# A change to a kernel

A Trainium2 kernel in raw Bass for eight cores. Each change is traced through the code before it is run; then its result is given, and at the end why.

## The inputs

From the reference program:

~~~python
D_MODEL = 1024
BATCH = 1
SEQ = 512
DEPTH = 2
Q_BLOCK = 128
SB_HEADS = 8
SB_HEAD_DIM = 64
MLA_HEADS = 8
MLA_NOPE_DIM = 64
MLA_ROPE_DIM = 32
MLA_V_DIM = 64
MLA_Q_RANK = 768
MLA_KV_RANK = 256
ROPE_THETA = 10000.0
CONV_WIDTH = D_MODEL
CONV_K = 3
D_FF = 2816
LN_EPS = 1e-5
RMS_EPS = 1e-6
DEEPNORM_ALPHA = (2 * DEPTH) ** 0.25
DEEPNORM_BETA = (8 * DEPTH) ** -0.25
N_EVEN = (DEPTH + 1) // 2
N_ODD = DEPTH // 2
SB_WIDTH = SB_HEADS * SB_HEAD_DIM
MLA_WIDTH = MLA_HEADS * MLA_V_DIM
MIX_IN_SPLITS = (SB_WIDTH, 2 * SB_WIDTH, 3 * SB_WIDTH,
                 3 * SB_WIDTH + MLA_Q_RANK, 3 * SB_WIDTH + MLA_Q_RANK + MLA_KV_RANK)
MIX_IN_WIDTH = 3 * SB_WIDTH + MLA_Q_RANK + MLA_KV_RANK + MLA_ROPE_DIM
kernel_name = "hybrid_stickbreak_mla_shortconv_macaron"
_drawn_inputs = setup_inputs
def setup_inputs(seed: int = 0) -> dict:
    key = jax.random.key(seed)
    ks = jax.random.split(key, 16)
    n = lambda k, shape: jax.random.normal(k, shape, jnp.float32)
    mix_out_in = SB_WIDTH + MLA_WIDTH
    return {
        "x": n(ks[0], (BATCH, SEQ, D_MODEL)),
        "ln_g": 1.0 + 0.02 * n(ks[1], (DEPTH, 3, D_MODEL)),
        "ln_b": 0.02 * n(ks[2], (DEPTH, 3, D_MODEL)),
        "ffn_w_gate": _dense(ks[3], (DEPTH, 2, D_MODEL, D_FF), D_MODEL),
        "ffn_w_up": _dense(ks[4], (DEPTH, 2, D_MODEL, D_FF), D_MODEL),
        "ffn_w_down": _dense(ks[5], (DEPTH, 2, D_FF, D_MODEL), D_FF, DEEPNORM_BETA),
        "mix_w_in": _dense(ks[6], (N_EVEN, D_MODEL, MIX_IN_WIDTH), D_MODEL),
        "mla_q_norm_g": 1.0 + 0.02 * n(ks[7], (N_EVEN, MLA_Q_RANK)),
        "mla_w_uq": _dense(ks[8], (N_EVEN, MLA_Q_RANK, MLA_HEADS * (MLA_NOPE_DIM + MLA_ROPE_DIM)), MLA_Q_RANK),
        "mla_kv_norm_g": 1.0 + 0.02 * n(ks[9], (N_EVEN, MLA_KV_RANK)),
        "mla_w_ukv": _dense(ks[10], (N_EVEN, MLA_KV_RANK, MLA_HEADS * (MLA_NOPE_DIM + MLA_V_DIM)), MLA_KV_RANK),
        "mix_w_out": _dense(ks[11], (N_EVEN, mix_out_in, D_MODEL), mix_out_in, DEEPNORM_BETA),
        "conv_w_in": _dense(ks[12], (N_ODD, D_MODEL, 3 * CONV_WIDTH), D_MODEL),
        "conv_w": _dense(ks[13], (N_ODD, CONV_K, CONV_WIDTH), CONV_K),
        "conv_w_out": _dense(ks[14], (N_ODD, CONV_WIDTH, D_MODEL), CONV_WIDTH, DEEPNORM_BETA),
    }
def setup_inputs(seed=0):
    import zlib
    import numpy as np
    out = dict(_drawn_inputs(seed))
    spreads = {}
    factors = {'mla_q_norm_g': 8.0, 'mla_kv_norm_g': 8.0}
    for name, (base, spread) in spreads.items():
        noise = np.random.default_rng([zlib.crc32(name.encode()), seed]).standard_normal(out[name].shape)
        drawn = base * np.exp(spread * noise) if base else spread * noise
        out[name] = __import__('jax').numpy.asarray(drawn.astype(out[name].dtype))
    for name, factor in factors.items():
        out[name] = (out[name] * factor).astype(out[name].dtype)
    return out
~~~

## The kernel

This version passes the check below. Parts that the changes do not touch are left out, as marked.

~~~python
from contextlib import ExitStack
import numpy as np
import concourse.bass as bass
from concourse import mybir
F32 = mybir.dt.float32
F32R = mybir.dt.float32r
ALU = mybir.AluOpType
ACT = mybir.ActivationFunctionType
AX = mybir.AxisListType
CORES = 8
P = 128
S = 512
# ... lines 13 to 15 left out
TT = S // P
# ... lines 17 to 40 left out
GROUP = HEADS // 2
GW = GROUP * R
# ... lines 43 to 96 left out
C_MIXER = C_HALO_FIRST + R + -(P + R) % 8
C_TRI, C_ONES, C_OWN_ROWS, C_REST_COLS, C_TRI_OWN = (C_MIXER + P * n for n in range(5))
# ... lines 99 to 102 left out
C_COLS = C_ROPE + TT * ROPE
# ... lines 104 to 130 left out
POOL_LO = [U_CQ + 3, U_QSB + 1]
def build_trunk(nc, x, stream, ln_g, ln_b, q_norm_g, kv_norm_g, taps_in, consts, out):
    with ExitStack() as ctx:
        at = [16512]
        def place(name, shape, dt, offset=None):
            size = int(np.prod(shape[1:])) * 4
            if offset is None:
                offset = at[0]
                at[0] += size + -size % 32
            return nc.alloc_sbuf_tensor_at(name, shape, dt, offset=offset)
        def sem(name):
            return ctx.enter_context(nc.semaphore(name))
        w_at = at[0]
        w_hi = [place(f"w_hi{s}", [P, UNIT], F32R) for s in range(SLOTS)]
        w_lo = [place(f"w_lo{s}", [P, UNIT], F32R) for s in range(SLOTS)]
        raw_at = at[0]
        raw = [place(f"raw{s}", [P, UNIT], F32) for s in range(SLOTS)]
        a_lo = [place(f"a_lo{s}", [P, 4, K4, P], F32R, raw_at + 4 * UNIT * s) for s in range(SLOTS)]
        left7_hi = [place(f"left7_hi{a}", [P, 7, K4, P], F32R, w_at + 7 * 2048 * a) for a in range(2)]
        sums_at = w_at + 2 * 7 * 2048
        sums = [place(f"sums{a}", [P, 4, K4, P], F32, sums_at + 4 * UNIT * a) for a in range(2)]
        sums_lo = [place(f"sums_lo{a}", [P, 4, K4, P], F32R, sums_at + 4 * UNIT * a) for a in range(2)]
        cst_at = at[0]
        cst = place("cst", [P, C_COLS], F32)
        qg = place("qg", [P, Q_RANK], F32)
        kvg = place("kvg", [P, KV_RANK], F32)
        taps = place("taps", [P, 3, KT], F32)
        gb_at = at[0]
        gb = place("gb", [P, 2, D], F32)
        stats = place("stats", [P, 2, 6], F32)
        mean_var = place("mean_var", [P, 2], F32)
        veps = place("veps", [P, 1], F32)
        rstd = place("rstd", [P, 1], F32)
        half_neg = place("half_neg", [P, 1], F32)
        sq_sum = place("sq_sum", [P, 1 + TT], F32)
        mean_sq = place("mean_sq", [P, 1 + TT], F32)
        rms = place("rms", [P, 1 + TT], F32)
        neg_max = place("neg_max", [P, HEADS], F32)
        p_sum = place("p_sum", [P, HEADS], F32)
        z0 = at[0]
        xT_hi = place("xT_hi", [P, KT, S], F32R)
        xT_lo = place("xT_lo", [P, KT, S], F32R)
        xn = place("xn", [P, TT, D], F32)
        h = place("h", [P, FT, S], F32)
        left_at = at[0]
        h_up = place("h_up", [P, 2, S], F32, left_at)
        more_left_at = left_at + 8448
        tail_at = more_left_at + 4 * UNIT
        KB = 1024
        left_hi = [place(f"left_hi{n}", [P, 2, S], F32R, left_at + at_n) for n, at_n in enumerate((14 * KB, 0))]
        left_lo = [place(f"left_lo{n}", [P, 2, S], F32R, left_at + at_n) for n, at_n in enumerate((18 * KB, 4 * KB))]
        block_at_x = {"B11": z0, "B21": z0 + 8 * KB, "T1": z0 + 16 * KB, "T2": z0 + 24 * KB, "B22": z0 + 32 * KB,
                      "T3": z0 + 40 * KB, "B12": z0 + 84 * KB, "T4": left_at + 4 * KB}
        xb_hi = {b: place(f"{b}_hi", [P, K4, TOK], F32R, o) for b, o in block_at_x.items()}
        xb_lo = {b: place(f"{b}_lo", [P, K4, TOK], F32R, o + 4 * KB) for b, o in block_at_x.items()}
        xb_full = {b: place(f"{b}_full", [P, K4, TOK], F32, block_at_x[b] + 4 * KB) for b in ("T1", "T2", "T3", "T4")}
        xb_full.update({b: place(f"{b}_full", [P, K4, TOK], F32, o) for b, o in (("B11", z0 + 76 * KB),
                                                                              ("B21", z0 + 80 * KB))})
        down0_hi = place("down0_hi", [P, UNIT], F32R, z0)
        down0_lo = place("down0_lo", [P, UNIT], F32R, z0 + 8 * KB)
        spare_at = z0 + 36 * KB
        cq_nat = place("cq_nat", [P, Q_RANK], F32, spare_at)
        qsb_nat = place("qsb_nat", [P, SB_W], F32, spare_at + 3 * KB)
        q_nat = place("q_nat", [P, HEADS, MQ], F32, spare_at + 5 * KB)
        rot = [place(f"rot{n}", [P, HEADS * ROT], F32, spare_at + 8 * KB + 512 * n) for n in range(4)]
        qT_sb = place("qT_sb", [P, GROUP, PW], F32, spare_at + 10 * KB)
        block_at = z0 + 52 * KB
        kT_sb = place("kT_sb", [P, GROUP, S], F32, block_at)
        v_sb = place("v_sb", [P, TT, SB_W], F32, block_at + 8 * KB)
        kT_mla = place("kT_mla", [P, HEADS, S], F32, block_at + 16 * KB)
        v_mla = place("v_mla", [P, TT, SB_W], F32, block_at + 32 * KB)
        qT_mla = place("qT_mla", [P, HEADS, R], F32, spare_at + 12 * KB + 64)
        ckv_nat = place("ckv_nat", [P, TT, CKV], F32, tail_at)
        ckvT_hi = place("ckvT_hi", [P, KVK, S], F32R, gb_at)
        ckvT_lo = place("ckvT_lo", [P, KVK, S], F32R, gb_at + 4 * KB)
        sticks = [place("stick0", [P, TT, GW], F32, tail_at), place("stick1", [P, TT, GW], F32, z0)]
        sbw = [place(f"sbw{g}", [P, TT, GW], F32, z0 + 4224 * (1 + g)) for g in range(2)]
        prob = [place(f"prob{n}", [P, S], F32, at_n) for n, at_n in
                enumerate((tail_at, tail_at + 2 * KB, tail_at + 4 * KB, spare_at + 8 * KB))]
        pT = [place(f"pT{n}", [P, TT, PAIR, R], F32, left_at + 4224 + 2112 * n) for n in range(2)]
        more_at = [z0 + 8 * KB * n for n in range(4)] + [spare_at, spare_at + 8 * KB, more_left_at, cst_at + 4 * C_MIXER]
        xo_hi = place("xo_hi", [P, KT, R], F32R, left_at)
        xo_lo = place("xo_lo", [P, KT, R], F32R, left_at + 2112)
        mixT_hi = place("mixT_hi", [P, KT, R], F32R, left_at)
        mixT_lo = place("mixT_lo", [P, KT, R], F32R, left_at + 2112)
        hT_hi = [place(f"hT_hi{n}", [P, 2, R], F32R, left_at + 4224 + 544 * n) for n in range(2)]
        hT_lo = [place(f"hT_lo{n}", [P, 2, R], F32R, left_at + 5312 + 544 * n) for n in range(2)]
        cqT_hi = place("cqT_hi", [P, QK, R], F32R, left_at + 10624)
        cqT_lo = place("cqT_lo", [P, QK, R], F32R, left_at + 12224)
        h_nat = [place(f"h_nat{n}", [P, CHUNK], F32, tail_at + KB * n) for n in range(2)]
        g_nat = place("g_nat", [P, CHUNK], F32, tail_at + 2 * KB)
        u_nat = place("u_nat", [P, SB_W], F32, tail_at)
        c_nat = place("c_nat", [P, SB_W], F32, tail_at + 2 * KB)
        conv_tap = place("conv_tap", [P, GROUP, OWN], F32, tail_at + 2 * KB)
        b_nat = place("b_nat", [P, SB_W], F32, tail_at + 4 * KB)
        conv_acc = place("conv_acc", [P, GROUP, OWN], F32, tail_at + 6 * KB)
        xo_own = place("xo_own", [P, KT, OWN], F32, left_at)
        mix_own = place("mix_own", [P, KT, OWN], F32, left_at + 4224)
        hT_own = [place(f"hT_own{n}", [P, 2, OWN], F32, left_at + 4224 + 512 * n) for n in range(2)]
        y_high = place("y_high", [P, HALF], F32, tail_at)
        raw += [place(f"raw_block{n}", [P, UNIT], F32, block_at + 8 * KB * n) for n in range(BLOCKS)]
        raw += [place(f"raw_more{n}", [P, UNIT], F32, more_at[n]) for n in range(MORE)]
        raw += [place(f"raw_freed{n}", [P, UNIT], F32, w_at + 8 * KB * (n % 2 * SLOTS + n // 2)) for n in range(2 * SLOTS)]
        ps = ctx.enter_context(nc.psum_tensor("ps", [P, 8, 512], F32))
        ps_flat = ps[:].rearrange("p b n -> p (b n)")
        ident = cst[:, C_IDENT:C_IDENT + P]
        keep = cst[:, C_KEEP:C_KEEP + TT * R].rearrange("p (t q) -> p t q", t=TT)
        penalty = cst[:, C_PEN:C_PEN + TT * R].rearrange("p (t q) -> p t q", t=TT)
        causal = cst[0:R, C_CAUSAL:C_CAUSAL + S]
        rope = cst[:, C_ROPE:C_ROPE + TT * ROPE].rearrange("p (t n) -> p t n", t=TT)
        halo_first = cst[0:R, C_HALO_FIRST:C_HALO_FIRST + R]
        x_in = [sem(f"x_in{t}") for t in range(TT)]
        ident_in = sem("ident_in")
        consts_in = sem("consts_in")
        gains_in = sem("gains_in")
        first_in = [sem(f"first_in{n}") for n in range(2)]
        raw_full = [sem(f"raw_full{s}") for s in range(RAW_SLOTS)]
        gb_full = sem("gb_full")
        out_stored = sem("out_stored")
        w_hi_done = sem("w_hi_done")
        w_lo_done = sem("w_lo_done")
        pool_lo_done = sem("pool_lo_done")
        unit_done = sem("unit_done")
        y_done = sem("y_done")
        a_hi_done = sem("a_hi_done")
        a_lo_done = sem("a_lo_done")
        sums_ready = sem("sums_ready")
        product_done = sem("product_done")
        part_kept = sem("part_kept")
        corner_done = sem("corner_done")
        xb_hi_done = sem("xb_hi_done")
        xb_copied = sem("xb_copied")
        xb_ready = sem("xb_ready")
        t_made = sem("t_made")
        turned = sem("turned")
        xT_hi_done = sem("xT_hi_done")
        xT_ready = sem("xT_ready")
        var_ready = sem("var_ready")
        rstd_ready = sem("rstd_ready")
        x_done = sem("x_done")
        pool_ready = sem("pool_ready")
        dve_step = sem("dve_step")
        act_step = sem("act_step")
        silu_done = sem("silu_done")
        h_done = sem("h_done")
        left_hi_done = sem("left_hi_done")
        left_ready = sem("left_ready")
        cq_squared = sem("cq_squared")
        ckv_squared = sem("ckv_squared")
        mean_ready = sem("mean_ready")
        rms_ready = sem("rms_ready")
        cq_ready = sem("cq_ready")
        cq_turned = sem("cq_turned")
        cqT_hi_done = sem("cqT_hi_done")
        cqT_ready = sem("cqT_ready")
        qsb_copied = sem("qsb_copied")
        qsb_turned = sem("qsb_turned")
        q_cleared = sem("q_cleared")
        qsb_ready = sem("qsb_ready")
        ckv_ready = sem("ckv_ready")
        ckv_turned = sem("ckv_turned")
        ckvT_hi_done = sem("ckvT_hi_done")
        ckvT_ready = sem("ckvT_ready")
        kr_placed = sem("kr_placed")
        qn_copied = sem("qn_copied")
        qr_ready = sem("qr_ready")
        q_turned = sem("q_turned")
        qT_ready = sem("qT_ready")
        ksb_done = sem("ksb_done")
        ksb_act = sem("ksb_act")
        ksb_dve = sem("ksb_dve")
        vsb_done = sem("vsb_done")
        vsb_act = sem("vsb_act")
        vsb_dve = sem("vsb_dve")
        kn_done = sem("kn_done")
        kn_act = sem("kn_act")
        kn_dve = sem("kn_dve")
        mv_done = sem("mv_done")
        mv_act = sem("mv_act")
        mv_dve = sem("mv_dve")
# ... lines 311 to 316 stand in the diff
        sb_pv_done = sem("sb_pv_done")
        s_done = sem("s_done")
        max_ready = sem("max_ready")
        exp_done = sem("exp_done")
        p_ready = sem("p_ready")
        p_turned = sem("p_turned")
        pT_copied = sem("pT_copied")
        mla_pv_done = sem("mla_pv_done")
        mix_hi_done = sem("mix_hi_done")
        mix_ready = sem("mix_ready")
        g_done = sem("g_done")
        ho_done = sem("ho_done")
        ho_turned = sem("ho_turned")
        hT_hi_done = sem("hT_hi_done")
        hT_ready = sem("hT_ready")
        c_copied = sem("c_copied")
        b_copied = sem("b_copied")
        u_done = sem("u_done")
        ub_turned = sem("ub_turned")
        y_high_copied = sem("y_high_copied")
        def done(u):
            if u in STAGE_LAST:
                n = STAGE_LAST.index(u)
                return y_done, 2 * TT + 2 * n
            return unit_done, u + 1 - sum(last < u for last in STAGE_LAST)
        def lo_done(u):
            if u in POOL_LO:
                return pool_lo_done, POOL_LO.index(u) + 1
            return w_lo_done, u + 1 - sum(v < u for v in POOL_LO)
        def split_places(u):
            return (down0_hi, down0_lo) if u == U_DOWN else (w_hi[u % SLOTS], w_lo[u % SLOTS])
        def blocks4(u):
            return raw[RAW_SLOT[u]][:].rearrange("p (b k n) -> p b k n", b=4, k=K4)
        def tile_of(u, f):
            return h[:, u + f, :] if u % 2 == 0 else h_up[:, f, :]
        def words(u, parts):
            if u == U_DOWN:
                return [w[:].rearrange("p (k n) -> p k n", k=parts) for w in (down0_hi, down0_lo)]
            return [w[u % SLOTS][:, 0:WIDTH[u]].rearrange("p (k n) -> p k n", k=parts) for w in (w_hi, w_lo)]
        OWN_FFNS = (U_FFN2, U_FFN3, U_FFN4)
        Y_BANKS = {1: (2, 3), 2: (4, 5), 3: (4, 5), 4: (4, 5), 5: (4, 5)}
        TURN_BANK = 6
        SPARE_BANK = 0
        UKV_BANKS = (2, 3)
        KSB_BANKS, VSB_BANKS = (3, 7, 4, 5), (4, 5)
        MLA_S_BANKS, MLA_T_BANKS, MLA_PV_BANKS = (0, 1), (6, 7), (2, 3)
        SB_PV_BANKS = (0, 1)
        CONV_TURN_BANKS = ((3, 6), (7, 0))
        ROWS = {1: R, 2: R, 3: R, 4: OWN, 5: OWN}
        block = ctx.enter_context(nc.Block())
        @block.sync
        def _(sp):
            room = {U_OUT: done(U_UQ + 2), U_OUT + 1: (q_turned, 1), U_OUT + 3: (s_done, GROUP),
                    U_FFN2 + 3: (s_done, HEADS), U_FFN2 + 4: (mla_pv_done, GROUP), U_FFN2 + 5: done(U_VSB + 1),
                    U_FFN2 + 6: done(U_VSB + 1), U_FFN2 + 9: (z_done, 2), U_FFN2 + 10: (z_done, 2),
                    U_FFN2 + 12: (logw_ready, 2), U_FFN2 + 13: (sb_pv_done, 2), U_FFN2 + 14: (sb_pv_done, 2),
                    U_FFN2 + 15: (sb_pv_done, 2)}
            def load_unit(u):
                s = RAW_SLOT[u]
                before = [v for v in range(u) if RAW_SLOT[v] == s]
                if before:
                    sp.wait_ge(*(lo_done(before[-1]) if U_DOWN <= before[-1] < U_COUT else done(before[-1])))
                elif s >= FREED0:
                    sp.wait_ge(*done(split_last((s - FREED0) // 2)))
                elif U_BLOCKS <= u < U_BLOCKS + BLOCKS:
                    sp.wait_ge(left_ready, 2 * (u - U_BLOCKS) + 3)
                if u in room:
                    sp.wait_ge(*room[u])
                sp.dma_start(raw[s][:, 0:WIDTH[u]], stream[u, :, 0:WIDTH[u]]).then_inc(raw_full[s], 16)
            def load_x(t):
                sp.dma_start(xn[:, t, :], x[t * P:(t + 1) * P, :]).then_inc(x_in[t], 16)
            sp.dma_start(ident, consts[:, C_IDENT:C_IDENT + P]).then_inc(ident_in, 16)
            for half, (cut, part) in enumerate(zip(FIRST_CUTS, first_in)):
                for t in (2 * half, 2 * half + 1):
                    load_x(t)
                sp.dma_start(raw[0][:, cut], stream[0, :, cut]).then_inc(part, 16)
            load_unit(1)
            load_unit(2)
            sp.dma_start(cst[:, P:C_COLS], consts[:, P:C_COLS]).then_inc(consts_in, 16)
# ... lines 396 to 408 left out
        def _(pe):
# ... lines 410 to 419 left out
            def wait_raw(u, parts):
                pe.wait_ge(raw_full[RAW_SLOT[u]], 16 * RAW_FILL[u])
                return raw[RAW_SLOT[u]][:].rearrange("p (k n) -> p k n", k=parts)
# ... lines 423 to 515 left out
            for u in range(U_DOWN, U_CQ - 2):
# ... lines 517 to 521 left out
                for n, (t, half) in enumerate(order):
# ... lines 523 to 662 left out
                if n == 1:
                    pe.wait_ge(ksb_dve, 1)
                for i in range(TT):
                    mm = pe.transpose(ps[:, MLA_T_BANKS[n % 2], i * R:(i + 1) * R],
                                      prob[n % 4][0:R, i * P:(i + 1) * P], ident[0:R, 0:R])
                mm.then_inc(p_turned, 1)
            def mla_mix(m):
                pe.wait_ge(pT_copied, PAIR * (m + 1))
                if m == 0:
                    pe.wait_ge(mv_act, 2)
                    pe.wait_ge(mv_dve, 2)
                for i in range(TT):
                    mm = pe.matmul(ps[:, MLA_PV_BANKS[m // PAIR], m % PAIR * PW:(m % PAIR + 1) * PW], v_mla[:, i, m * P:(m + 1) * P],
                                   pT[m % 2][:, i, :, :], start=i == 0, stop=i == TT - 1)
                mm.then_inc(mla_pv_done, 1)
            wait_unit(U_KSB)
            keys(0, 0)
            pe.wait_ge(ckv_ready, TT + 1)
            for t in range(TT):
                cut = slice(t * P, (t + 1) * P)
                for k in range(KVK):
                    pe.transpose(ps[:, 4 + k, cut], ckv_nat[:, t, k * P:(k + 1) * P], ident)
                mm = pe.transpose(ps[0:MQ, 6, cut], ckv_nat[:, t, CKV - MQ:CKV], ident)
            mm.then_inc(ckv_turned, 1)
            wait_unit(U_KSB + 1)
            keys(0, 1)
            keys(1, 0)
            keys(1, 1)
            pe.wait_ge(qn_copied, 1)
            pe.wait_ge(qr_ready, 1)
            for n in range(HEADS):
                mm = pe.transpose(ps[0:MQ, n // GROUP, (n % GROUP) * R:(n % GROUP + 1) * R], q_nat[0:R, n, :],
                                  ident[0:R, 0:R])
            mm.then_inc(q_turned, 1)
            pe.wait_ge(qsb_ready, 2)
            pe.wait_ge(ksb_act, 1)
            pe.wait_ge(ckvT_ready, 1)
            wait_unit(U_UKV)
            for m in range(GROUP):
                latent_keys(m)
            keys(2, 0)
            mla_scores(0)
            mla_scores(1)
            keys(2, 1)
            mla_scores(2)
            keys(3, 0)
            mla_scores(3)
            mla_turn(0)
            keys(3, 1)
            mla_turn(1)
            mla_scores(4)
            latent_values(0)
            latent_values(1)
            mla_turn(2)
            mla_scores(5)
            latent_values(2)
            latent_values(3)
            mla_turn(3)
            mla_scores(6)
            wait_unit(U_VSB)
            values(0, 0)
            mla_mix(0)
            mla_turn(4)
            mla_scores(7)
            wait_unit(U_VSB + 1)
            values(0, 1)
            mla_mix(1)
            mla_turn(5)
            values(1, 0)
            mla_turn(6)
            values(1, 1)
            mla_mix(2)
            mla_turn(7)
            def scores(g):
                for i in range(TT):
                    for j in range(PAIR):
                        m = PAIR * g + j
                        mm = pe.matmul(ps[:, 4 * g + i, j * PW:(j + 1) * PW], kT_sb[:, m, i * P:(i + 1) * P],
# ... lines 741 to 754 stand in the diff
                pe.wait_ge(sbw_ready, g + 1)
                for j in range(PAIR):
                    m, cut = PAIR * g + j, slice(j * PW, (j + 1) * PW)
                    for i in range(TT):
                        mm = pe.matmul(ps[:, SB_PV_BANKS[g], cut], v_sb[:, i, m * P:(m + 1) * P], sbw[g][:, i, cut],
                                       start=i == 0, stop=i == TT - 1)
                mm.then_inc(sb_pv_done, 1)
            def out_unit(n):
                u = U_OUT + n
                wait_unit(u)
                hi, lo = words(u, 2)
                for half in range(2):
                    cut = slice(half * HALF, (half + 1) * HALF)
                    for k in range(2):
                        kt = (GROUP + 2 * n + k) % KT
                        mm = own_product(Y_BANKS[1][half], HALF, (mixT_hi[:, kt, :], mixT_lo[:, kt, :]),
                                         (hi[:, k, cut], lo[:, k, cut]), n == k == 0, n == 3 and k == 1)
                    if n == 3:
                        mm.then_inc(y_done, 1)
                if n < 3:
                    mm.then_inc(unit_done, 1)
            pe.wait_ge(max_ready, HEADS)
            pe.wait_ge(ksb_act, 2)
            pe.wait_ge(ksb_dve, 2)
            values(2, 0)
            mla_mix(3)
            values(2, 1)
            pe.wait_ge(mix_ready, 4)
            scores(0)
            values(3, 0)
            values(3, 1)
            cumulate(0)
            pe.wait_ge(vsb_act, 2)
            pe.wait_ge(vsb_dve, 2)
            scores(1)
            pe.wait_ge(logw_ready, 1)
            out_unit(0)
            out_unit(1)
            cumulate(1)
            sb_mix(0)
            sb_mix(1)
            pe.wait_ge(mix_ready, 6)
            out_unit(2)
            pe.wait_ge(mix_ready, 8)
            out_unit(3)
            def xo_left(kt):
                return xo_hi[:, kt, :], xo_lo[:, kt, :]
            def own_ready(k, half):
                pe.wait_ge(xT_ready, 2 * TT + 2 * (k - 2) + half + 1)
            def keep_clock(n):
                for _ in range(n):
                    pe.matmul(ps[:, SPARE_BANK, 0:P], ident, ident, start=True, stop=True)
            def own_ffn(k, base, nth):
                a, b, d = ffn_units(base)
                rows_n = ROWS[k]
                def h_left(i, f):
                    return hT_hi[i % 2][:, f, :], hT_lo[i % 2][:, f, :]
                def gate_up(u, i, k0):
                    wait_unit(u)
                    hi, lo = words(u, 4)
                    for q in range(4):
                        kt = k0 + q
                        mm = own_product(i % 2, 2 * CHUNK, xo_left(kt), (hi[:, q, :], lo[:, q, :]), kt == 0,
                                         kt == KT - 1)
                    mm.then_inc(unit_done, 1)
                def turn_hidden(i):
                    pe.wait_ge(ho_done, CHUNKS * nth + i + 1)
                    for f in range(2):
                        mm = pe.transpose(ps[:, 2 + i % 2, f * rows_n:(f + 1) * rows_n],
                                          h_nat[i % 2][0:rows_n, f * P:(f + 1) * P], ident[0:rows_n, 0:rows_n])
                    mm.then_inc(ho_turned, 1)
                def down(i):
                    u, last = d[i], i == CHUNKS - 1
                    wait_unit(u)
                    pe.wait_ge(hT_ready, CHUNKS * nth + i + 1)
                    hi, lo = words(u, 2)
                    for half in range(2):
                        cut = slice(half * HALF, (half + 1) * HALF)
# ... lines 833 to 919 left out
            for j in range(2):
                for n, read in enumerate((c_copied, u_done, b_copied)):
# ... lines 922 to 938 left out
        def _(act):
            steps = [0]
            def step(inst):
                inst.then_inc(act_step, 1)
                steps[0] += 1
# ... lines 944 to 1008 left out
            for n, block in enumerate(("T1", "T3", "T2", "T4")):
# ... lines 1010 to 1118 left out
            def mla_mix_high(b):
                act.wait_ge(mla_pv_done, PAIR * (b + 1))
                for a in range(2):
                    rows_a = slice(HD * a, HD * a + HD)
                    src = ps[rows_a, MLA_PV_BANKS[b], 0:GW].rearrange("p (j a q) -> p j a q", j=PAIR, a=2)
                    mix_high(rows_a, slice(GROUP + PAIR * b, GROUP + PAIR * (b + 1)), src[:, :, a, :])
            def sb_mix_high(g):
                act.wait_ge(sb_pv_done, g + 1)
                for a in range(2):
                    rows_a = slice(HD * a, HD * a + HD)
                    src = ps[rows_a, SB_PV_BANKS[g], 0:GW].rearrange("p (j a q) -> p j a q", j=PAIR, a=2)
                    mix_high(rows_a, slice(PAIR * g, PAIR * (g + 1)), src[:, :, a, :])
            act.preload_act_table_set("natural_log_exp_and_others")
            def softplus(g):
                z = ps[:, 4 * g:4 * g + 4, 0:GW]
                act.wait_ge(z_done, g + 1)
                step(act.activation(sticks[g][:], z, ACT.Abs))
                act.wait_ge(act_step, steps[0])
                step(act.activation(sticks[g][:], sticks[g][:], ACT.Exp, scale=-1.0))
                act.wait_ge(act_step, steps[0])
                act.activation(sticks[g][:], sticks[g][:], ACT.Ln, bias=1.0).then_inc(log_ready, 1)
            def weights(g):
                act.wait_ge(logw_ready, g + 1)
                act.activation(sbw[g][:], sbw[g][:], ACT.Exp).then_inc(sbw_ready, 1)
# ... lines 1143 to 1233 left out
        def _(dve):
            steps = [0]
            def step(inst):
                inst.then_inc(dve_step, 1)
                steps[0] += 1
            def settle():
                dve.wait_ge(dve_step, steps[0])
# ... lines 1241 to 1266 left out
            def norm_stats(n, rows_n, t, banks, scale, stage):
                rows_ = slice(0, rows_n)
                y0 = 2 * t if stage == 0 else 2 * TT + 2 * (stage - 1)
                for half, cut in enumerate(halves()):
                    y = ps[rows_, banks[half], :]
                    if stage >= 4 and half == 1:
                        dve.wait_ge(y_high_copied, stage - 3)
                        y = y_high[rows_, :]
                    else:
                        dve.wait_ge(y_done, y0 + half + 1)
                    step(dve.scalar_tensor_tensor(xn[rows_, t, cut], xn[rows_, t, cut], ALPHA / scale, y,
                                                  ALU.mult, ALU.add))
                    settle()
                    step(dve.bn_stats(stats[rows_, half, :], xn[rows_, t, cut]))
                settle()
                step(dve.bn_aggr(mean_var[rows_, :], stats[rows_, :, :].rearrange("p a b -> p (a b)")))
                settle()
                dve.tensor_scalar(veps[rows_, :], mean_var[rows_, 1:2], LN_EPS / scale ** 2, None,
                                  ALU.add).then_inc(var_ready, 1)
            def norm_apply(n, rows_n, t, stage):
                rows_ = slice(0, rows_n)
                dve.wait_ge(gb_full, 32 * (stage + 1))
                for cut in halves() if stage else [slice(0, D)]:
                    step(dve.scalar_tensor_tensor(xn[rows_, t, cut], xn[rows_, t, cut], mean_var[rows_, 0:1],
                                                  gb[rows_, 0, cut], ALU.subtract, ALU.mult))
                    settle()
                    dve.wait_ge(rstd_ready, n + 1)
                    dve.scalar_tensor_tensor(xn[rows_, t, cut], xn[rows_, t, cut], rstd[rows_, :], gb[rows_, 1, cut],
                                             ALU.mult, ALU.add).then_inc(x_done, 1)
# ... lines 1296 to 1331 left out
            for t, cut in enumerate(halves_t):
                inst = dve.tensor_tensor(xb_full["T1"][:, :, cut], turned_block(2 + t, 0), xb_full["B11"][:, :, cut],
                                         ALU.subtract)
            inst.then_inc(t_made, 1)
            for t, cut in enumerate(halves_t):
                inst = dve.tensor_tensor(xb_full["T3"][:, :, cut], turned_block(2 + t, 1), xb_full["T3"][:, :, cut],
# ... lines 1338 to 1340 left out
            for t, cut in enumerate(halves_t):
                inst = dve.tensor_tensor(xb_full["T2"][:, :, cut], turned_block(2 + t, 1), xb_full["T1"][:, :, cut],
# ... lines 1343 to 1350 left out
            for n, block in enumerate(("T1", "T3", "T2", "T4")):
# ... lines 1352 to 1356 left out
            def make_sums(u):
# ... lines 1358 to 1361 left out
                step(dve.tensor_tensor(s[:, S1, :, :], a[:, A21, :, :], a[:, A22, :, :], ALU.add))
                dve.tensor_tensor(s[:, S3, :, :], a[:, A11, :, :], a[:, A21, :, :], ALU.subtract)
                settle()
                step(dve.tensor_tensor(s[:, S2, :, :], s[:, S1, :, :], a[:, A11, :, :], ALU.subtract))
                settle()
# ... lines 1367 to 1379 left out
            def corner11(u):
# ... lines 1381 to 1383 left out
                dve.tensor_tensor(c, c, product(u, 1), ALU.add).then_inc(corner_done, 1)
            def corner22(u):
                dve.wait_ge(part_kept, kept_parts(u, K_U4))
                dve.tensor_tensor(corner(u, 1, 1), corner(u, 0, 1), product(u, 2), ALU.add).then_inc(corner_done, 1)
            def corner12(u):
                dve.wait_ge(product_done, products(u, D_P3))
                c = corner(u, 0, 1)
                dve.tensor_tensor(c, c, product(u, 3), ALU.add).then_inc(corner_done, 1)
            def corner21(u):
                dve.wait_ge(*done(u))
                c = corner(u, 1, 0)
                dve.tensor_tensor(c, c, product(u, 2), ALU.add).then_inc(corner_done, 1)
# ... lines 1396 to 1456 left out
            def root_mean(col, n_cols, width, scale):
                rows_ = slice(0, R if col == 0 else P)
                dve.tensor_scalar(mean_sq[rows_, col:col + n_cols], sq_sum[rows_, col:col + n_cols],
                                  1.0 / (width * scale ** 2), RMS_EPS / scale ** 2, ALU.mult,
                                  ALU.add).then_inc(mean_ready, 1)
            dve.wait_ge(cq_squared, 1)
            root_mean(0, 1, Q_RANK, MLA_SCALE)
            dve.wait_ge(gains_in, 32)
            dve.wait_ge(rms_ready, 1)
            dve.scalar_tensor_tensor(cq_nat[0:R, :], ps_flat[0:R, 0:Q_RANK], rms[0:R, 0:1], qg[0:R, :], ALU.mult,
                                     ALU.mult).then_inc(cq_ready, 1)
            turn_lo(3)
            split_lo(U_CKV + 1)
            split_lo(U_UQ)
            dve.wait_ge(cqT_hi_done, 1)
            dve.tensor_tensor(cqT_lo[:], ps[:, 3, 0:QK * R].rearrange("p (k n) -> p k n", k=QK), cqT_hi[:],
                              ALU.subtract).then_inc(cqT_ready, 1)
            dve.wait_ge(qsb_turned, 1)
            dve.wait_ge(q_cleared, 1)
            for a in range(2):
                rows_a = slice(HD * a, HD * a + HD)
                dve.tensor_copy(qT_sb[rows_a, :, a * R:(a + 1) * R],
                                ps[rows_a, 2, 0:GW].rearrange("p (m q) -> p m q", m=GROUP)).then_inc(qsb_ready, 1)
            split_lo(U_UQ + 1)
            split_lo(U_UQ + 2)
            dve.wait_ge(ckv_squared, TT)
            root_mean(1, TT, KV_RANK, 1.0)
            def rotate(x1, x2, cos, sin, out1, out2, scratch, ready):
                a, b, c, d = scratch
                dve.tensor_tensor(a, x1, cos, ALU.mult)
                step(dve.tensor_tensor(b, x2, sin, ALU.mult))
                dve.tensor_tensor(c, x2, cos, ALU.mult)
                step(dve.tensor_tensor(d, x1, sin, ALU.mult))
                dve.wait_ge(dve_step, steps[0] - 1)
                step(dve.tensor_tensor(out1, a, b, ALU.subtract))
                dve.wait_ge(dve_step, steps[0] - 1)
                dve.tensor_tensor(out2, c, d, ALU.add).then_inc(ready, 1)
            k_rot = ps[:, 4:4 + TT, KV_RANK:CKV]
            dve.wait_ge(consts_in, 32)
            rotate(k_rot[:, :, 0:ROT], k_rot[:, :, ROT:ROPE], rope[:, :, 0:ROT], rope[:, :, ROT:ROPE],
                   ckv_nat[:, :, KV_RANK:KV_RANK + ROT], ckv_nat[:, :, KV_RANK + ROT:CKV],
                   [r[:, 0:TT * ROT].rearrange("p (t n) -> p t n", t=TT) for r in rot], ckv_ready)
            split_lo(U_KSB)
            settle()
            dve.wait_ge(rms_ready, 2)
            for t in range(TT):
                dve.scalar_tensor_tensor(ckv_nat[:, t, 0:KV_RANK], ps[:, 4 + t, 0:KV_RANK], rms[:, 1 + t:2 + t],
                                         kvg[:], ALU.mult, ALU.mult).then_inc(ckv_ready, 1)
            split_lo(U_KSB + 1)
            dve.wait_ge(*done(U_KSB - 1))
            dve.wait_ge(ckv_ready, 1)
            q_rot = ps[0:R, 1, 0:HEADS * ROPE].rearrange("p (h n) -> p h n", h=HEADS)
            cos, sin = (rope[0:R, 0, n * ROT:(n + 1) * ROT].unsqueeze(1).broadcast_to([R, HEADS, ROT])
                        for n in range(2))
            rotate(q_rot[:, :, 0:ROT], q_rot[:, :, ROT:ROPE], cos, sin, q_nat[0:R, :, HD:HD + ROT],
                   q_nat[0:R, :, HD + ROT:MQ], [r[0:R, :].rearrange("p (h n) -> p h n", h=HEADS) for r in rot],
                   qr_ready)
            dve.wait_ge(ckvT_hi_done, 1)
            dve.tensor_tensor(ckvT_lo[:], ps[:, 4:4 + KVK, :], ckvT_hi[:], ALU.subtract).then_inc(ckvT_ready, 1)
            split_lo(U_UKV)
            def keys_copy(m):
                dve.wait_ge(*((ksb_done, m + 1) if m < GROUP - 1 else done(U_KSB + 1)))
                dve.tensor_copy(kT_sb[:, m, :], ps[:, KSB_BANKS[m], :]).then_inc(ksb_dve, 1)
            def latent_keys_copy(m):
                dve.wait_ge(kn_done, m + 1)
                for a in range(2):
                    dve.tensor_copy(kT_mla[0:HD, 2 * m + a, :],
                                    ps[HD * a:HD * a + HD, UKV_BANKS[m % 2], :]).then_inc(kn_dve, 1)
            def latent_values_copy(t):
                dve.wait_ge(*((mv_done, t + 1) if t < TT - 1 else done(U_UKV)))
                dve.tensor_copy(v_mla[:, t, :], ps[:, UKV_BANKS[t % 2], :]).then_inc(mv_dve, 1)
            def values_copy(t):
                dve.wait_ge(*((vsb_done, t + 1) if t < TT - 1 else done(U_VSB + 1)))
                dve.tensor_copy(v_sb[:, t, :], ps[:, VSB_BANKS[t % 2], :]).then_inc(vsb_dve, 1)
            def per_head(mask):
                return mask.unsqueeze(2).broadcast_to([P, TT, GROUP, R])
            def heads(w):
                return w.rearrange("p t (m q) -> p t m q", m=GROUP)
            def stick(g):
                z = ps[:, 4 * g:4 * g + 4, 0:GW]
                dve.wait_ge(log_ready, g + 1)
                step(dve.scalar_tensor_tensor(sticks[g][:], z, 0.0, sticks[g][:], ALU.max, ALU.add))
# ... lines 1539 to 1544 stand in the diff
                                  ALU.add).then_inc(logw_ready, 1)
            def mix_low(n, rows_g, tiles, src):
                dve.wait_ge(mix_hi_done, n + 1)
                dve.tensor_tensor(mixT_lo[rows_g, tiles, :], src, mixT_hi[rows_g, tiles, :],
                                  ALU.subtract).then_inc(mix_ready, 1)
            def mla_mix_low(b):
                for a in range(2):
                    rows_a = slice(HD * a, HD * a + HD)
                    src = ps[rows_a, MLA_PV_BANKS[b], 0:GW].rearrange("p (j a q) -> p j a q", j=PAIR, a=2)
                    mix_low(PAIR * b + a, rows_a, slice(GROUP + PAIR * b, GROUP + PAIR * (b + 1)), src[:, :, a, :])
            def sb_mix_low(g):
                for a in range(2):
                    rows_a = slice(HD * a, HD * a + HD)
                    src = ps[rows_a, SB_PV_BANKS[g], 0:GW].rearrange("p (j a q) -> p j a q", j=PAIR, a=2)
                    mix_low(GROUP + PAIR * g + a, rows_a, slice(PAIR * g, PAIR * (g + 1)), src[:, :, a, :])
            def mla_max(n):
                dve.wait_ge(s_done, n + 1)
                if n >= 4:
                    dve.wait_ge(p_turned, n - 3)
                p = prob[n % 4][0:R, :]
                step(dve.tensor_tensor(p, ps[0:R, MLA_S_BANKS[n % 2], :], causal, ALU.add))
                settle()
                dve.tensor_reduce(neg_max[0:R, n:n + 1], p, AX.X, ALU.max, negate=True).then_inc(max_ready, 1)
            def mla_norm(n):
                dve.wait_ge(exp_done, n + 1)
                step(dve.reciprocal(p_sum[0:R, n:n + 1], p_sum[0:R, n:n + 1]))
                settle()
                p = prob[n % 4][0:R, :]
                dve.tensor_scalar(p, p, p_sum[0:R, n:n + 1], None, ALU.mult).then_inc(p_ready, 1)
            keys_copy(1)
            dve.wait_ge(q_turned, 1)
            dve.tensor_copy(qT_mla[0:MQ, :, :].rearrange("p (b h) q -> p b h q", b=2),
                            ps[0:MQ, 0:2, 0:GW].rearrange("p b (h q) -> p b h q", h=GROUP)).then_inc(qT_ready, 1)
            latent_keys_copy(1)
            latent_keys_copy(3)
            mla_max(0)
            mla_max(1)
            mla_norm(0)
            mla_norm(1)
            mla_max(2)
            mla_norm(2)
            mla_max(3)
            mla_norm(3)
            keys_copy(3)
            split_lo(U_VSB)
            mla_max(4)
            latent_values_copy(1)
            split_lo(U_VSB + 1)
            mla_norm(4)
            mla_max(5)
            latent_values_copy(3)
            mla_norm(5)
            split_lo(U_OUT)
            mla_max(6)
            mla_norm(6)
            mla_max(7)
            mla_norm(7)
            mla_mix_low(0)
            values_copy(1)
            mla_mix_low(1)
            stick(0)
            values_copy(3)
            split_lo(U_OUT + 1)
            split_lo(U_OUT + 2)
            log_weights(0)
            stick(1)
            split_lo(U_OUT + 3)
            split_lo(U_FFN2)
            log_weights(1)
            sb_mix_low(0)
            sb_mix_low(1)
            close_own(1, 1.0)
            def own_ffn(k, base, nth):
                a, b, d = ffn_units(base)
                rows_n = ROWS[k]
                def hidden_lo(i):
                    dve.wait_ge(hT_hi_done, CHUNKS * nth + i + 1)
                    dve.tensor_tensor(hT_lo[i % 2][:], ps[:, 2 + i % 2, 0:2 * rows_n].rearrange("p (f q) -> p f q", f=2),
# ... lines 1623 to 1658 left out
            def conv_half(j):
                u_bank, b_bank = CONV_TURN_BANKS[j]
                u = ps[:, u_bank, 0:GW].rearrange("p (m q) -> p m q", m=GROUP)
# ... lines 1662 to 1665 left out
                def tap(n, dst):
                    w = taps[:, n, GROUP * j:GROUP * (j + 1)].unsqueeze(2).broadcast_to([P, GROUP, OWN])
                    step(dve.tensor_tensor(dst[:], u[:, :, n:n + OWN], w, ALU.mult))
                    settle()
                tap(0, conv_acc)
                for n in range(1, 3):
                    tap(n, conv_tap)
                    step(dve.tensor_tensor(conv_acc[:], conv_acc[:], conv_tap[:], ALU.add))
                    settle()
                gate = ps[:, b_bank, 0:GW].rearrange("p (m q) -> p m q", m=GROUP)[:, :, HALO:R]
# ... lines 1676 to 1697 left out
        def _(pool):
# ... lines 1699 to 1723 left out
            for n, (rows_n, cols) in enumerate(((R, slice(0, 1)), (P, slice(1, 1 + TT)))):
                pool.wait_ge(mean_ready, n + 1)
                for c in range(cols.start, cols.stop):
                    inst = pool.tensor_tensor(rms[0:rows_n, c:c + 1], mean_sq[0:rows_n, c:c + 1], half_neg[0:rows_n, :],
# ... lines 1728 to 1740 left out
    place = core * OWN + np.concatenate([np.arange(OWN), np.arange(-HALO, 0), np.arange(OWN, S - HALO)])
    return place % S
def shape_constants(core):
# ... lines 1744 to 1747 left out
    c[:, C_TRI:C_TRI + P] = row >= col
    c[:, C_ONES:C_ONES + P] = 1.0
    c[:, C_OWN_ROWS:C_OWN_ROWS + P] = row < R
    c[:, C_REST_COLS:C_REST_COLS + P] = col >= R
    order = np.arange(P) + np.where(np.arange(P) < OWN, 2 * S, np.where(np.arange(P) < R, S, 0))
    c[:, C_TRI_OWN:C_TRI_OWN + P] = order[:, None] >= order[None, :]
# ... lines 1754 to 1764 left out
def weight_stream(w):
# ... lines 1766 to 1803 left out
    for j in range(2):
        for n, part in enumerate((1, 2, 0)):
# ... lines 1806 to 1823 left out
    for core in range(CORES):
# ... lines 1825 to 1834 left out
~~~

## The check

Each version is built for the chip and then run in the instruction-level simulator with its race detector on. The run must end, and the outputs must be finite and agree with the reference within bounds. A version can fail by a data race, a semaphore race, a deadlock, NaN or inf, wrong values, a read of memory that it has not written, or a refusal by the build. The simulator fills memory that was never written with NaN and refuses most reads of bytes that still belong to an earlier tile.

## Change 1, to the kernel above

~~~diff
--- before.py
+++ after.py
@@ -311,6 +311,7 @@
         z_done = sem("z_done")
         log_ready = sem("log_ready")
         stick_ready = sem("stick_ready")
+        later_ready = sem("later_ready")
         cum_done = sem("cum_done")
         logw_ready = sem("logw_ready")
         sbw_ready = sem("sbw_ready")
@@ -741,14 +742,15 @@
                                        qT_sb[:, m, :], start=j == 0, stop=False, skip_group_check=True)
                 mm.then_inc(z_done, 1)
             def cumulate(g):
-                pe.wait_ge(stick_ready, g + 1)
+                pe.wait_ge(later_ready, g + 1)
                 for i in range(TT):
+                    later = [sticks[g][:, TT - 1, :]] if i == TT - 2 else [sbw[g][:, i, :]] if i < TT - 2 else []
                     if i == 0:
-                        parts = [(0, C_TRI_OWN)] + [(j, C_REST_COLS) for j in range(1, TT)]
+                        parts = [(sticks[g][:, 0, :], C_TRI_OWN)] + [(r, C_REST_COLS) for r in later]
                     else:
-                        parts = [(0, C_OWN_ROWS), (i, C_TRI)] + [(j, C_ONES) for j in range(i + 1, TT)]
-                    for n, (j, c) in enumerate(parts):
-                        mm = pe.matmul(ps[:, 4 * g + i, 0:GW], cst[:, c:c + P], sticks[g][:, j, :], start=False,
+                        parts = [(sticks[g][:, 0, :], C_OWN_ROWS), (sticks[g][:, i, :], C_TRI)] + [(r, C_ONES) for r in later]
+                    for n, (rows_, c) in enumerate(parts):
+                        mm = pe.matmul(ps[:, 4 * g + i, 0:GW], cst[:, c:c + P], rows_, start=False,
                                        stop=n == len(parts) - 1, skip_group_check=True)
                 mm.then_inc(cum_done, 1)
             def sb_mix(g):
@@ -1539,6 +1541,10 @@
                 settle()
                 dve.tensor_tensor(heads(sticks[g][:]), heads(sticks[g][:]), per_head(keep),
                                   ALU.mult).then_inc(stick_ready, 1)
+                dve.wait_ge(stick_ready, g + 1)
+                step(dve.tensor_tensor(sbw[g][:, 1, :], sticks[g][:, 2, :], sticks[g][:, 3, :], ALU.add))
+                settle()
+                dve.tensor_tensor(sbw[g][:, 0, :], sticks[g][:, 1, :], sbw[g][:, 1, :], ALU.add).then_inc(later_ready, 1)
             def log_weights(g):
                 dve.wait_ge(cum_done, g + 1)
                 dve.tensor_tensor(heads(sbw[g][:]), heads(ps[:, 4 * g:4 * g + 4, 0:GW]), per_head(penalty),
~~~

### Trace

1. The diff, hunk by hunk.
   - Hunk 1 adds the semaphore `later_ready`.
   - Hunk 2, PE `cumulate(g)`: the wait moves from `stick_ready` to `later_ready`. The moving operands for the later tiles become `sbw[g][:, 0, :]` (i=0), `sbw[g][:, 1, :]` (i=1) or `sticks[g][:, 3, :]` (i=2). The banks remain `4 * g + i`.
   - Hunk 3, DVE `stick(g)`: a self-wait on `stick_ready`, then two adds into rows 1 and 0 of `sbw[g]`. The second add increments `later_ready`.

2. Sizes. `TT = S // P` is 4. Eight cores own 64 tokens each; `pT`, `GW = GROUP * R` and the spacing `z0 + 4224 * (1 + g)` fit R = 66, GROUP = 4, GW = 264, since 4·264·4 = 4224 bytes. One row of `sbw` or `sticks` is 1056 bytes per partition. No new tensor is placed, so the SBUF total does not grow.

3. Is the sum still the same sum?
   - i=0 before: tile 0 through `C_TRI_OWN`, plus tiles 1, 2 and 3 through `C_REST_COLS`. After: `sbw` row 0, which is stick 1 + (stick 2 + stick 3), through the same constant.
   - i=1: `C_OWN_ROWS` on tile 0, `C_TRI` on tile 1, `C_ONES` on row 1 = stick 2 + stick 3.
   - i=2: `TT - 2` is 2, so `later` is stick 3.
   - i=3: `later` is empty, leaving tile 0 and tile 3.
   
   By linearity every column receives the same total apart from fp32 rounding. `stop` still falls on the last part of each i.

4. Do the new adds read finished data? `dve.wait_ge(stick_ready, g + 1)` holds the first add until the masked sticks are written. `settle()` lies between the write of row 1 and its read by the second add. `later_ready` sits on the second add, which comes after both, so PE sees both rows and the sticks complete. Counts: stick(0) gives 1, stick(1) gives 2, and `cumulate` asks for 1 and 2. All operands are F32 in SBUF at full partitions, legal for VectorE and as matmul moving operands of 264 columns.

5. Can the new wait lock? `cumulate(0)` needs stick(0), which needs `log_ready` 1, which needs `z_done` 1 from `scores(0)`, earlier on PE. `cumulate(1)` needs stick(1). On DVE that follows `log_weights(0)`, which needs `cum_done` 1, already issued by PE before `scores(1)`. No cycle appears.

6. Are the sums overwritten while PE reads them? `log_weights(g)` writes all of `sbw[g]`, but only after `dve.wait_ge(cum_done, g + 1)`, and that increment is on the last matmul of `cumulate(g)`. The Trainium skill's TensorE page says matmuls complete in program order, so every read of rows 0 and 1 is over by then.

7. Who holds the bytes of `sbw[0]` before its now earlier first write? `xT_hi` is placed at `z0` as [P, KT, S], 2048 bytes per kt row; D = 1024 gives KT = 8, so it covers z0 to z0+16384. `sbw[0]` starts at z0+4224. Row 0 covers 4224..5280 and row 1 covers 5280..6336. In `xT_hi`, kt=2 covers 4096..6144, and its tokens 384..511 (tile 3) lie at 5632..6144, wholly inside row 1 of `sbw[0]`.

8. When does PE last read `xT_hi`? The order is `scores(0)`, `values(3, 0)`, `values(3, 1)`, `cumulate(0)`. The body of `values` is left out. `values_copy(t)` takes its result to `v_sb[:, t, :]`, with the final one at `done(U_VSB + 1)`, so `values(3, ·)` is the value projection of token tile 3, and it needs the transposed activations of that tile. `room` agrees: it holds `U_FFN2 + 5` and `+ 6` until `done(U_VSB + 1)`, as loads over the `xT` area would require, though the slot table is not printed.

9. What ordered the old first write of `sbw[0]`? It was in `log_weights(0)`, behind `cum_done` 1, and `cumulate(0)` follows `values(3, 1)` on PE. That covered the reuse of those bytes.

10. What orders the new first write? stick(0) waits for `log_ready` 1, from `softplus(0)`, which waits for `z_done` 1 on the last matmul of `scores(0)`. That precedes both `values(3, ·)` calls. DVE's preceding calls are `mla_mix_low(0)`, `values_copy(1)` and `mla_mix_low(1)`. `values_copy(1)` waits for `vsb_done` 2, which is tile 1. `mla_mix_low(1)` feeds `mix_ready` 4, which PE awaits before `scores(0)`. `values_copy(3)`, the copy that waits for `done(U_VSB + 1)`, stands after stick(0). Nothing printed puts the two adds behind `values(3, 0)` or `values(3, 1)`.

11. Could PE be held back or pushed ahead some other way? `values(3, ·)` reuses bank 5 of `VSB_BANKS`, so it can at most need `values_copy(1)`, which comes before stick(0). The reads by `values(3, ·)` and the DVE writes therefore have no edge in either direction. Timing may put the PE reads first, since the softplus takes three activations and stick several vector operations, but that is not an order.

12. Group 1, the same question: `sbw[1]` is at z0+8448, within kt 4 to 6. stick(1) needs `z_done` 2 from `scores(1)`, which PE issues after `values(3, 1)` and `cumulate(0)`. Since matmuls complete in order, those reads are over. This group closes. Later loads over z0 appear to be held by `(sb_pv_done, 2)`, after all uses.

13. Weighing: the arithmetic, the counts and group 1 hold. The early write of `sbw[0][:, 1, :]` over `xT_hi[:, 2, 384:512]` is unordered against the value projection of tile 3. Wrong values would need the write to win the timing, whereas a race detector can report the missing edge on any schedule. The part resting on inference is the hidden body of `values`. The forecast is a data race on SBUF between PE reads and a DVE write.

Verdict before the run: it fails with a data race (chance of passing: 10 in 100).

### Result

The version failed with a data race.

~~~text
RaceCondition: Single-core race (core 0)
WRITE(sbw0_133) without proper synchronization with prior op READ(xT_hi_82) which is PE instruction #2986, but this WRITE is only synchronized with PE instructions through #2978.
Prior Instruction I-3758 :  PE Matmult out=[dt.float32@ps_set+2560:[[4096, 128], [1, 512]]] in=[dt.float32r@w_lo2_54_set+1024:[[2048, 128], [1, 512]], dt.float32r@xT_hi_82_set+1408:[[4096, 128], [1, 128]]] start_tensor_calc=False stop_tensor_calc=False tile_size=(128, 128) tile_position=(0, 0) 
Current Instruction I-7344 : DVE TensorTensor wait:S[stick_ready]>=1 out=[dt.float32@sbw0_133_set+264:[[1056, 128], [1, 264]]] in=[dt.float32@stick0_131_set+528:[[1056, 128], [1, 264]], dt.float32@stick0_131_set+792:[[1056, 128], [1, 264]]] op=AluOpType.add  update:S[dve_step]++1
~~~

## Trying a fix

Step 10 found it: DVE write I-7344, `sbw0` +264 (row 1), has PE only through #2978, while #2986 reads `xT_hi` +1408 (kt 2, token 384). The early add needs a wait for `done(U_VSB + 1)`; group 1 is already ordered by `z_done` 2.

~~~diff
--- before.py
+++ after.py
@@ -1543,4 +1543,6 @@
                                   ALU.mult).then_inc(stick_ready, 1)
                 dve.wait_ge(stick_ready, g + 1)
+                if g == 0:
+                    dve.wait_ge(*done(U_VSB + 1))
                 step(dve.tensor_tensor(sbw[g][:, 1, :], sticks[g][:, 2, :], sticks[g][:, 3, :], ALU.add))
                 settle()
~~~

`values_copy(3)` already relies on this count, so it likely covers `values(3, 1)` and every earlier read of `xT_hi`. PE issues those calls before `cumulate(0)` waits for `later_ready`, and they likely need only `values_copy(1)` from DVE, so no cycle appears. The next `unit_done` increment, in `out_unit(0)`, follows `logw_ready` 1. No space is added. The remaining risk is another use of the early-written bytes in a left-out line. Chance of passing: 90 in 100.

The patched version passed the check.

The run confirms that the wait on `done(U_VSB + 1)` orders the early adds behind the reads and that no second fault was hidden; the patched version was not run on a chip. It cures the race and keeps the whole change. It gives up the overlap of group 0's adds with `values(3, ·)`. That this count covers those calls, and what they need from DVE, was guessed from left-out lines.

## Why change 1 failed

The deciding rule is in the Trainium skill's overview: engines run independently, and unsynchronised access to one memory is a real hazard. Before the change `cum_done` protected these bytes, since `log_weights(0)` made the first write to `sbw[0]`. A chip could corrupt the value projection if DVE arrived first; which side arrives first on a chip was not tested.

The trace in hindsight. Steps 7 to 10 decided it, and they hold: the shared bytes, and a wait that ends before the value projection of tile 3 begins. The message does not name `z_done`, but its order of PE instructions agrees. Steps 8 and 11 rested on the left-out body of `values`; the message settles that tile 3 of `xT_hi` is read after the last ordered PE instruction, and the passing run of the patched version fits their reading that `values(3, ·)` needs nothing from DVE later than `values_copy(1)`.

To carry over. When a change uses an overlaid buffer as scratch earlier than before, list the last reads and writes of every tensor sharing its bytes and check that the new first write waits behind them, not merely behind the semaphore that orders its own inputs.
